# A change to a kernel

A Trainium2 kernel in Tile for eight cores. Each change is traced through the code before it is run; then its result is given, and at the end why.

## The inputs

From the reference program:

~~~python
D_MODEL = 2048
BATCH = 1
SEQ = 256
DEPTH = 2
CTX_LEN = 256
GRID_W = 64
D_MIX = D_MODEL
MLA_HEADS = 8
MLA_NOPE = 128
MLA_ROPE = 64
MLA_V = 128
MLA_W = MLA_HEADS * MLA_V
Q_LORA = 512
KV_LORA = 256
ROPE_THETA = 10000.0
Q_BLOCK = 128
SCALE = (MLA_NOPE + MLA_ROPE) ** -0.5
HY_W = D_MIX - MLA_W
CONV_W = 3
FILT_EMB = 33
FILT_HIDDEN = 64
FILT_TARGET = 1e-2
FILT_FAST_DECAY = 0.3
FILT_SLOW_DECAY = 1.5
EPS = 1e-6
OFF_Q = 0
OFF_KV = OFF_Q + Q_LORA
OFF_KR = OFF_KV + KV_LORA
OFF_GM = OFF_KR + MLA_ROPE
OFF_HY = OFF_GM + MLA_W
OFF_GH = OFF_HY + 3 * HY_W
N_IN = OFF_GH + HY_W
kernel_name = "hymba_mla_hyena_prefix_dit"
F32 = jnp.float32
_drawn_inputs = setup_float32
def setup_float32(seed: int = 0) -> dict:
    key = jax.random.key(0)
    ks = iter(jax.random.split(key, 32))
    def nrm(shape, s):
        return jax.random.normal(next(ks), shape, F32) * s
    def gain(shape):
        return 1.0 + nrm(shape, 0.05)
    return {
        "x": nrm((BATCH, SEQ, D_MODEL), 1.0),
        "c": nrm((BATCH, D_MODEL), 1.0),
        "ctx": nrm((BATCH, CTX_LEN, D_MODEL), 1.0),
        "c_ctx": nrm((D_MODEL,), 1.0),
        "ada_w": nrm((DEPTH, D_MODEL, 3 * D_MODEL), 0.5 * D_MODEL ** -0.5),
        "ada_b": nrm((DEPTH, 3 * D_MODEL), 0.01),
        "pre_g": gain((DEPTH, D_MODEL)),
        "w_in": nrm((DEPTH, D_MODEL, N_IN), D_MODEL ** -0.5),
        "q_norm_g": gain((DEPTH, Q_LORA)),
        "w_uq": nrm((DEPTH, Q_LORA, MLA_HEADS * (MLA_NOPE + MLA_ROPE)), Q_LORA ** -0.5),
        "kv_norm_g": gain((DEPTH, KV_LORA)),
        "w_ukv": nrm((DEPTH, KV_LORA, MLA_HEADS * (MLA_NOPE + MLA_V)), KV_LORA ** -0.5),
        "conv_w": nrm((DEPTH, CONV_W, 3 * HY_W), CONV_W ** -0.5),
        "conv_b": nrm((DEPTH, 3 * HY_W), 0.02),
        "filt_w1": nrm((DEPTH, FILT_EMB, FILT_HIDDEN), FILT_EMB ** -0.5),
        "filt_b1": nrm((DEPTH, FILT_HIDDEN), 0.1),
        "filt_freq": gain((DEPTH, FILT_HIDDEN)),
        "filt_w2": nrm((DEPTH, FILT_HIDDEN, FILT_HIDDEN), FILT_HIDDEN ** -0.5),
        "filt_b2": nrm((DEPTH, FILT_HIDDEN), 0.1),
        "filt_w3": nrm((DEPTH, FILT_HIDDEN, 2 * HY_W), FILT_HIDDEN ** -0.5),
        "hy_D": nrm((DEPTH, HY_W), 1.0),
        "grp_g_mla": gain((DEPTH, MLA_W)),
        "grp_g_hy": gain((DEPTH, HY_W)),
        "w_out": nrm((DEPTH, D_MIX, D_MODEL), D_MIX ** -0.5),
        "post_g": gain((DEPTH, D_MODEL)),
    }
def setup_float32(seed=0):
    import zlib
    import numpy as np
    out = dict(_drawn_inputs(seed))
    spreads = {}
    factors = {'ada_b': 2.745,
     'q_norm_g': 8.0,
     'kv_norm_g': 3.339,
     'conv_b': 5.001,
     'filt_freq': 3.584,
     'grp_g_mla': 3.481,
     'grp_g_hy': 4.139}
    for name, (base, spread) in spreads.items():
        noise = np.random.default_rng([zlib.crc32(name.encode()), seed]).standard_normal(out[name].shape)
        drawn = base * np.exp(spread * noise) if base else spread * noise
        out[name] = __import__('jax').numpy.asarray(drawn.astype(out[name].dtype))
    for name, factor in factors.items():
        out[name] = (out[name] * factor).astype(out[name].dtype)
    return out
def setup_inputs():
    return {k: jnp.asarray(v).astype(jnp.bfloat16) for k, v in setup_float32(0).items()}
~~~

## The kernel

This version passes the check below. Parts that the changes do not touch are left out, as marked.

~~~python
import math
import numpy as np
import ml_dtypes
from concourse import mybir
import concourse.bass as bass
BF = mybir.dt.bfloat16
F32 = mybir.dt.float32
ACTF = mybir.ActivationFunctionType
ALU = mybir.AluOpType
AX = mybir.AxisListType
ALL8 = ("core_a", "core_b", "hbm")
GROUPS = [list(range(8))]
EPS = 1e-6
SCALE = (128 + 64) ** -0.5
def input_shard_spec():
    return {
        "x": (None, None, ALL8),
        "ctx": (None, None, ALL8),
        "w_uq": (None, None, ALL8),
        "w_ukv": (None, None, ALL8),
    }
def _constants():
# ... lines 23 to 37 left out
    C, S = np.cos(ang), np.sin(ang)
# ... lines 39 to 44 left out
    col = np.tile(np.arange(64), rows)
    inv = 10000.0 ** (-np.arange(16) / 16)
    cosT = np.zeros((128, 256))
# ... lines 48 to 54 left out
    L = 256
# ... lines 56 to 67 left out
def kernel(tc, ins, outs):
# ... lines 69 to 77 left out
    with ExitStack() as es:
        pool = es.enter_context(tc.sbuf_pool(name="one", bufs=1))
        wk = es.enter_context(tc.sbuf_pool(name="work", bufs=2))
        psp = es.enter_context(tc.psum_pool(name="ps", bufs=8))
        def ps(shape, dt=F32, name="ps"):
            return psp.tile(shape, dt, name=name, tag="ps")
        def T(shape, dt, name):
            return pool.tile(shape, dt, name=name)
        from contextlib import contextmanager
        class Exchange:
            def __init__(self, cc, dsts):
                self.cc, self.dsts, self.inc = cc, dsts, {}
            def send(self, i, src, **kw):
                self.inc[i] = self.cc.remote_dma_broadcast_einops(self.dsts[i], src, remote_sem=self.cc.sems[i], **kw)
            def wait(self, i):
                self.cc.wait_inc(self.cc.sems[i], self.inc[i], acquire=[self.dsts[i]])
        @contextmanager
        def exchange(dsts):
            with tc.collective(replica_groups=GROUPS, shared_outs=dsts, sems=len(dsts)) as cc:
                yield Exchange(cc, dsts)
        def coll(dst, src, **kw):
            with exchange([dst]) as ex:
                ex.send(0, src, **kw)
                ex.wait(0)
        DEP = mybir.DependencyInfo(mybir.DependencyClass.Sync, mybir.DependencyReason.DATA)
        chain = []
        held = []
        def bulk(out_ap, in_ap):
            d = sp.dma_start(out=out_ap, in_=in_ap)
            if len(chain) >= 4:
                tc.add_manual_dep(d.ins, chain[-4].ins.name, DEP, reason="throttle")
            if held:
                tc.add_manual_dep(d.ins, held.pop().ins.name, DEP, reason="behind an exchange")
            chain.append(d)
        def hold(ins):
            held[:] = [ins]
# ... lines 114 to 120 left out
        def load_ada(l, m, k):
            t = adat[l, m, k] = wk.tile([128, 8, 256], BF, name=f"ada{l}{m}{k}", tag="ada", bufs=8)
            v = ins["ada_w"][l].rearrange("(h k p) (m g) -> h m p k g", p=128, h=2, m=3)
            bulk(t[:], v[k, m][:, :, feat])
# ... lines 125 to 155 left out
        GCOL = {"lora": 0, "x0": 1856, "x1": 2880, "v": 3904, "gh": 4928, "gm": 832}
        win = {}
        def load_win(l, g, c):
            if c == 0:
                win[l, g] = pool.tile([128, 2, 8, 128], BF, name=f"win{l}{g}", tag=f"win{g}")
            v = ins["w_in"][l].rearrange("(h i c p) n -> c h p i n", p=128, h=2, c=2)
            bulk_cols = bass.ds(pid * 128 + GCOL[g], 128)
            for h in range(2):
                bulk(win[l, g][:, c, h * 4:(h + 1) * 4, :], v[c, h][:, :, bulk_cols])
# ... lines 165 to 171 left out
        def load_small(l):
            a = T([128, 4, 192], BF, f"wuq{l}")
            bulk(a[:], ins["w_uq"][l].rearrange("(k p) n -> p k n", p=128))
            b = T([128, 2, 256], BF, f"wukv{l}")
            bulk(b[:], ins["w_ukv"][l].rearrange("(k p) n -> p k n", p=128))
            wuq[l], wukv[l] = a, b
        def load_wout(l):
            t = pool.tile([128, 2, 8, 256], BF, name=f"wout{l}", tag=f"wout{l}")
            v = ins["w_out"][l].rearrange("(g h i p) n -> g h p i n", g=2, h=2, p=128)
            for g in range(2):
                for h in range(2):
                    bulk(t[:, g, h * 4:(h + 1) * 4, :], v[g, h][:, :, feat])
            wout[l] = t
# ... lines 185 to 190 left out
        cosT, sinT = cd[0:64, 2048:2304], cd[0:64, 2304:2560]
# ... lines 192 to 194 left out
        def rsq(dst, src, scale):
            m = wk.tile(list(dst.shape), F32, name="rsm", tag=f"rsm{dst.shape[1]}", bufs=3)
            nc.vector.tensor_scalar(m[:], src, scale, EPS, ALU.mult, ALU.add)
            nc.gpsimd.tensor_tensor(dst, m[:], neghalf[:, 0:dst.shape[1]], ALU.pow)
        epst = T([128, 1], F32, "epst")
        nc.gpsimd.memset(epst[:], EPS)
        def rms_act(src, scale):
            m = wk.tile(list(src.shape), F32, name="rsa", tag=f"rsa{src.shape[1]}", bufs=3)
            nc.scalar.activation(m[:], src, ACTF.Sqrt, bias=epst[:], scale=scale)
            return m
        def rsq_act(dst, src, scale):
            m = rms_act(src, scale)
            if dst.dtype == BF:
                with nc.allow_low_precision(reason="multiplies bf16 rows"):
                    nc.vector.reciprocal(dst, m[:])
            else:
                nc.vector.reciprocal(dst, m[:])
        def load_sqrt():
            m = wk.tile([128, 1], F32, name="rsl", tag="rsl")
            nc.scalar.activation(m[:], epst[:], ACTF.Sqrt)
        def load_exp():
            m = wk.tile([128, 1], F32, name="rsl", tag="rsl")
            nc.scalar.activation(m[:], epst[:], ACTF.Exp)
        def act_copy(dst, src, **kw):
            nc.scalar.activation(dst, src, ACTF.Copy, **kw)
        FP = 520
# ... lines 221 to 223 left out
        EVERY = dict(repeat="R p f -> S p R f")
        def warm(n):
            pt = ps([128, 512], name="pwarm")
            for _ in range(n):
                nc.tensor.matmul(pt[:], idn, xr[:, 0:2, :].rearrange("p a b -> p (a b)"), start=True, stop=True)
        def silu_c():
            cT = ps([128, 32], BF, "cT")
            nc.tensor.transpose(cT[:], cst[:], idn[0:32, 0:32])
            cth = T([128, 32], F32, "cth")
            nc.scalar.activation(cth[:], cT[:], ACTF.Tanh, scale=0.5)
            csil = T([128, 32], F32, "csil")
            nc.vector.scalar_tensor_tensor(csil[:], cth[:], 1.0, cT[:], ALU.add, ALU.mult)
            nc.vector.tensor_scalar(sT[:].rearrange("p k v -> p v k"), csil[:].rearrange("p (v k) -> p v k", v=2), 0.5, None, ALU.mult)
        def col_params():
            pt = ps([128, 2, 10], BF)
            for b in range(2):
                nc.tensor.transpose(pt[:, b, :], crow[:, b * 128:(b + 1) * 128], idn[0:10, 0:10])
            nc.vector.tensor_copy(cpar[:], pt[:])
            for l in range(2):
                one = cpar[:, :, l * 3 + 1]
                nc.vector.tensor_scalar(one, one, 1.0, None, ALU.add)
        def ada_acc(l, m):
            pts = [ps([128, 2], name="pmod") for b in range(2)]
            for k in range(16):
                for b in range(2):
                    nc.tensor.matmul(pts[b][:], adat[l, m, k // 8][:, k % 8, b * 128:(b + 1) * 128], sT[:, k, :], start=(k == 0), stop=(k == 15))
            return pts
        def ada_scale(l, pts=None):
            t = A[l] = T([128, 2, 2], F32, f"A{l}")
            for b, pt in enumerate(pts or ada_acc(l, 1)):
                nc.vector.tensor_scalar(t[:, b], pt[:], cpar[:, b, l * 3 + 1:l * 3 + 2], cpar[:, b, 6 + l:7 + l], ALU.add, ALU.mult)
        def ada_shift(l):
            t = SH[l] = T([128, 2, 2], F32, f"SH{l}")
            for b, pt in enumerate(ada_acc(l, 0)):
                last = nc.vector.tensor_scalar(t[:, b], pt[:], cpar[:, b, l * 3:l * 3 + 1], None, ALU.add)
            return last
        def ada_gate(l, pts=None):
            t = G[l] = T([128, 2, 2], F32, f"G{l}")
            for b, pt in enumerate(pts or ada_acc(l, 2)):
                nc.vector.tensor_scalar(t[:, b], pt[:], cpar[:, b, l * 3 + 2:l * 3 + 3], cpar[:, b, 8 + l:9 + l], ALU.add, ALU.mult)
        def bf_row(r):
            rb = wk.tile([128, r.shape[1]], BF, name="rb", tag="rb", bufs=4)
            nc.vector.tensor_copy(rb[:], r[:])
            return rb[:]
        def token_rows(r, nm):
            nt = r.shape[1]
            rb = r if r.dtype == BF else bf_row(r)
            pt = ps([128, nt * 128], BF, name="row" + nm)
            for t in range(nt):
                nc.tensor.transpose(pt[:, t * 128:(t + 1) * 128], rb[:, t:t + 1].to_broadcast([128, 128]), idn)
            return pt
        def modulate(l, b, src):
            hl = wk.tile([128, 512], BF, name="hxl", tag="hxl")
            nc.vector.tensor_scalar(hl[:, 0:256], src[:, 0:256], A[l][:, b, 0:1], SH[l][:, b, 0:1], ALU.mult, ALU.add)
            modulate.last = nc.scalar.activation(hl[:, 256:512], src[:, 256:512], ACTF.Identity, bias=SH[l][:, b, 1:2], scale=A[l][:, b, 1:2])
            return hl[:]
        def hx_dst(l, c):
            g = hxg[l, c] = pool.tile([128, 8, FP], BF, name=f"hxg{l}{c}", tag=f"hxg{c}")
            return g[:, :, 0:512]
        FP = 520
        def hx_half(c, h):
            g = hxg[1, c, h] = pool.tile([128, 8, 256], BF, name=f"hxh{c}{h}", tag=f"hxg{c}" if h == 0 else f"fg{c}")
            if h == 0:
                hxg[1, c] = g
            return g[:]
        TWO_PI = 2.0 * math.pi
        MAGIC = 1.5 * 2 ** 23
        def range_sin(dst, pre, bcol):
            a = wk.tile([128, 256], F32, name="fa", tag="fa", bufs=1)
            nc.vector.tensor_scalar(a[:], pre, fpT[:, bcol:bcol + 1], fpT[:, 2:3], ALU.add, ALU.mult)
            n = wk.tile([128, 256], F32, name="fn", tag="fn", bufs=1)
            nc.vector.tensor_scalar(n[:], a[:], 1.0 / TWO_PI, MAGIC, ALU.mult, ALU.add)
            nc.vector.tensor_scalar(n[:], n[:], MAGIC, None, ALU.subtract)
            nc.vector.scalar_tensor_tensor(a[:], n[:], -TWO_PI, a[:], ALU.mult, ALU.add)
            nc.vector.tensor_scalar(a[:], a[:], 3.1415925, -3.1415925, ALU.min, ALU.max)
            nc.scalar.activation(dst, a[:], ACTF.Sin)
# ... lines 300 to 307 left out
        def filt_prep():
            pt = ps([128, 3], BF)
            nc.tensor.transpose(pt[:], frow[:], idn[0:3, 0:3])
            nc.vector.tensor_copy(fpT[:], pt[:])
            nc.vector.tensor_copy(w1f[:], fw1[:].rearrange("p l h -> p (l h)"))
        def filt_prep2():
            nc.vector.memset(w2f[:], 0.0)
            for l in range(2):
                nc.vector.tensor_copy(w2f[l * 64:(l + 1) * 64, l * 64:(l + 1) * 64], fw2[l * 64:(l + 1) * 64, :])
        def filt1():
            pt = ps([128, 256])
            nc.tensor.matmul(pt[:], w1f[:], zT[:], start=True, stop=True)
            range_sin(h1[:], pt[:], 0)
        def filt2():
            pt = ps([128, 256])
            nc.tensor.matmul(pt[:], w2f[:], h1[:], start=True, stop=True)
            range_sin(h2[:], pt[:], 1)
        def filt3():
            for l in range(2):
                for t in range(2):
                    pt = ps([128, 256])
                    nc.tensor.matmul(pt[:], h2[l * 64:(l + 1) * 64, t * 128:(t + 1) * 128],
                                     fw3[l * 64:(l + 1) * 64].rearrange("k b c -> k (b c)"), start=True, stop=True)
                    hh = wk.tile([128, 2, 128], F32, name="hh", tag="hh", bufs=2)
                    nc.vector.tensor_tensor(hh[:], pt[:].rearrange("p (b c) -> p b c", b=2), dec[:, t], ALU.mult)
                    nc.vector.tensor_tensor(hs[:, t, l, :], hh[:, 0], hh[:, 1], ALU.add)
                    if t == 0:
                        nc.vector.tensor_tensor(hs[0:1, 0, l, :], hs[0:1, 0, l, :], hyd[:, l, :], ALU.add)
                    nc.vector.tensor_tensor(hd[:, t, l, :], hh[:, 0], hh[:, 1], ALU.subtract)
        def filt4():
            for f in range(4):
                pt = ps([128, 256])
                src = hs if f < 2 else hd
                for t in range(2):
                    nc.tensor.matmul(pt[:], Fw[:, t, f * 128:(f + 1) * 128], src[:, t].rearrange("p l c -> p (l c)"), start=(t == 0), stop=(t == 1))
                act_copy(kf[:, f].rearrange("p l c -> p (l c)"), pt[:], scale=1.0 / 256)
        prmT = T([128, 64], F32, "prmT")
        gg = T([128, 64], F32, "gg")
        lgain = T([128, 2], F32, "lgain")
        def params():
            pt = ps([128, 64], BF)
            nc.tensor.transpose(pt[:], prm[:], idn[0:64, 0:64])
            nc.vector.tensor_copy(prmT[:], pt[:])
            plg = ps([128, 2])
            nc.tensor.matmul(plg[:], prm[:], oh[:], start=True, stop=True)
            nc.vector.tensor_copy(lgain[:], plg[:])
            nc.vector.tensor_scalar(gg[:], prmT[:], 0.5, None, ALU.mult)
        class Layer:
            def __init__(self, l):
                self.l = l
                self.nseg = 2 - l
                self.n = self.nseg * 256
                self.acc = {}
            def proj(self, g, c, part=range(8)):
                n = self.n
                if c == 0 and part[0] == 0:
                    self.acc[g] = ps([128, n], name="p" + g)
                pt, w = self.acc[g], win[self.l, g]
                for kk in part:
                    nc.tensor.matmul(pt[:], w[:, c, kk, :], hxg[self.l, c][:, kk, 0:n],
                                     start=(c == 0 and kk == 0), stop=(c == 1 and kk == 7))
            def lora(self, c, h):
                if c == 0:
                    self.acc["lora", h] = ps([128, 256], name="plora")
                for kk in range(8):
                    rhs = hxg[0, c][:, kk, h * 256:(h + 1) * 256] if self.l == 0 else hxg[1, c, h][:, kk, :]
                    nc.tensor.matmul(self.acc["lora", h][:], win[self.l, "lora"][:, c, kk, :], rhs,
                                     start=(c == 0 and kk == 0), stop=(c == 1 and kk == 7))
            def tok_sums(self, sq, nt):
                pt = ps([128, nt])
                for t in range(nt):
                    nc.tensor.matmul(pt[:, t:t + 1], sq[:, t * 128:(t + 1) * 128], ones[:, 0:1], start=True, stop=True)
                return pt
            def lora_dst(self):
                self.lg = pool.tile([128, 8, FP], BF, name="lg", tag="lg")
                return [self.lg[:, :, 0:256].bitcast(F32), self.lg[:, :, 256:FP].bitcast(F32)]
            def lora_half(self, h):
                l, pl = self.l, self.acc["lora", h]
                if h == 0:
                    self.lst = wk.tile([128, FP], BF, name="lst", tag="lst", bufs=1)
                    self.lsq = wk.tile([128, 512], BF, name="lsq", tag="sq")
                hs_ = slice(h * 256, (h + 1) * 256)
                nc.scalar.activation(self.lsq[:, hs_], pl[:], ACTF.Square)
                nc.vector.tensor_scalar(self.lst[:, hs_], pl[:], lgain[:, l:l + 1], None, ALU.mult)
                return self.lst[:, 0:256].bitcast(F32)
            def lora_tail(self):
                lst = self.lst
                pt = self.tok_sums(self.lsq, 4)
                self.lsent = nc.vector.tensor_copy(lst[:, 512:520].bitcast(F32), pt[:])
                return lst[:, 256:FP].bitcast(F32)
            def conv(self, g):
                l, pt, m = self.l, self.acc[g], {"x0": 0, "x1": 1, "v": 2}[g]
                col = lambda j: prmT[:, l * 9 + j * 3 + m: l * 9 + j * 3 + m + 1]
                b = prmT[:, 18 + l * 3 + m: 19 + l * 3 + m]
                o = wk.tile([128, self.nseg, 256], BF, name=f"cv{g}", tag=f"cv{g}", bufs=1)
                pv = pt[:].rearrange("p (s t) -> p s t", t=256)
                nc.scalar.activation(o[:].rearrange("p s t -> p (s t)"), pt[:], ACTF.Identity, bias=b, scale=col(1))
                nc.vector.scalar_tensor_tensor(o[:, :, 1:256], pv[:, :, 0:255], col(0), o[:, :, 1:256], ALU.mult, ALU.add)
                nc.vector.scalar_tensor_tensor(o[:, :, 0:255], pv[:, :, 1:256], col(2), o[:, :, 0:255], ALU.mult, ALU.add)
                setattr(self, "c" + g, o)
            def mul_u(self):
                self.u = wk.tile([128, self.n], BF, name="u", tag="u", bufs=1)
                flat = lambda t: t[:].rearrange("p s t -> p (s t)")
                nc.vector.tensor_tensor(self.u[:], flat(self.cx1), flat(self.cv), ALU.mult)
            def u_transpose(self):
                put = ps([128, 2, self.nseg, 128], BF)
                for s in range(self.nseg):
                    for t in range(2):
                        nc.tensor.transpose(put[:, t, s, :], self.u[:, s * 256 + t * 128: s * 256 + (t + 1) * 128], idn)
                self.uT = wk.tile([128, 2, self.nseg, 128], BF, name="uT", tag="uT", bufs=1)
                act_copy(self.uT[:], put[:])
            def u_freq(self):
                self.U = wk.tile([128, 4, self.nseg, 128], BF, name="U", tag="U", bufs=1)
                for half in range(2):
                    pU = ps([128, 2, self.nseg, 128])
                    for f2 in range(2):
                        f = half * 2 + f2
                        for t in range(2):
                            nc.tensor.matmul(pU[:, f2].rearrange("p s c -> p (s c)"), Fw[:, t, f * 128:(f + 1) * 128],
                                             self.uT[:, t].rearrange("p s c -> p (s c)"), start=(t == 0), stop=(t == 1))
                    act_copy(self.U[:, half * 2: half * 2 + 2], pU[:])
            def freq_mul(self):
                l, nseg, U = self.l, self.nseg, self.U
                def kb(half):
                    return kf[:, half * 2: half * 2 + 2, l, :].unsqueeze(2).to_broadcast([128, 2, nseg, 128])
                Y = self.Y = wk.tile([128, 4, nseg, 128], BF, name="Y", tag="Y", bufs=1)
                tm = wk.tile([128, 2, nseg, 128], BF, name="tm", tag="tm", bufs=2)
                tm2 = wk.tile([128, 2, nseg, 128], BF, name="tm2", tag="tm", bufs=2)
                nc.vector.tensor_tensor(Y[:, 0:2], U[:, 0:2], kb(0), ALU.mult)
                nc.vector.tensor_tensor(tm[:], U[:, 2:4], kb(1), ALU.mult)
                nc.vector.tensor_tensor(Y[:, 0:2], Y[:, 0:2], tm[:], ALU.subtract)
                yield
                nc.vector.tensor_tensor(Y[:, 2:4], U[:, 0:2], kb(1), ALU.mult)
                nc.vector.tensor_tensor(tm2[:], U[:, 2:4], kb(0), ALU.mult)
                nc.vector.tensor_tensor(Y[:, 2:4], Y[:, 2:4], tm2[:], ALU.add)
                yield
            def y_time(self):
                self.py = ps([128, self.n], name="py")
                for s in range(self.nseg):
                    for f in range(4):
                        nc.tensor.matmul(self.py[:, s * 256:(s + 1) * 256], self.Y[:, f, s, :], Iv[:, f, :], start=(f == 0), stop=(f == 3))
            def gate_act(self, g):
                self.th = wk.tile([128, self.n], BF, name="th", tag="th")
                nc.scalar.activation(self.th[:], self.acc[g][:], ACTF.Tanh, scale=0.5)
            def gate(self, g):
                sg = wk.tile([128, self.n], BF, name="s" + g, tag="s" + g, bufs=1)
                nc.vector.scalar_tensor_tensor(sg[:], self.th[:], 1.0, self.acc[g][:], ALU.add, ALU.mult)
                setattr(self, "s" + g, sg)
            def branch_seg(self, y, sq, src, sg, gcol, cs, own):
                nc.scalar.activation(sq[:, cs], src[:, own], ACTF.Square)
                nc.vector.scalar_tensor_tensor(y[:, cs], src[:, own], gg[:, gcol:gcol + 1], sg[:, cs], ALU.mult, ALU.mult)
            def hy_sums(self):
                self.branch_sums(*self.ht)
            def branch_sums(self, y, sq):
                n, nt = self.n, self.n // 128
                pt = self.tok_sums(sq, nt)
                self.sent = nc.vector.tensor_copy(y[:, n:n + 2 * nt].bitcast(F32), pt[:])
                return y[:, 0:n + 2 * nt].bitcast(F32)
            def branch_tiles(self, nm):
                y = wk.tile([128, FP], BF, name="y" + nm, tag="y" + nm, bufs=1)
                sq = wk.tile([128, self.n], BF, name="q" + nm, tag="sq")
                return y, sq
            def branch_dst(self, nm):
                t = pool.tile([128, 8, FP], BF, name="yg" + nm, tag={"h": "ygh", "m": "lg"}[nm])
                setattr(self, "g" + nm, t)
                return t[:, :, 0:self.n + self.n // 64].bitcast(F32)
            def branch_rstd(self, nm, inverse=True):
                n, nt = self.n, self.n // 128
                st = getattr(self, "g" + nm)[:, :, n:n + 2 * nt].bitcast(F32).rearrange("p r t -> p t r")
                m = wk.tile([128, nt], F32, name=f"sm{nm}", tag=f"sm{nm}", bufs=1)
                nc.vector.tensor_reduce(m[:], st, AX.X, ALU.add)
                if not inverse:
                    return rms_act(m[:], 1.0 / 1024)
                r = wk.tile([128, nt], F32, name=f"sr{nm}", tag=f"sr{nm}", bufs=1)
                rsq_act(r[:], m[:], 1.0 / 1024)
                return r
            def hy_raw(self):
                self.yh = wk.tile([128, self.n], BF, name="yr", tag="yr", bufs=1)
                nc.vector.tensor_tensor(self.yh[:], self.py[:], self.cx0[:].rearrange("p s t -> p (s t)"), ALU.mult)
                self.ht = self.branch_tiles("h")
                nc.scalar.activation(self.ht[1][:], self.yh[:], ACTF.Square)
            def hy_rows(self):
                y, n, l = self.ht[0], self.n, self.l
                self.sent = nc.vector.scalar_tensor_tensor(y[:, 0:n], self.yh[:], gg[:, 26 + l:27 + l], self.sgh[:], ALU.mult, ALU.mult)
                return y[:, 0:n + n // 64].bitcast(F32)
            def mla_seg(self, s):
                if s == 0:
                    self.mt = self.branch_tiles("m")
                cs = slice(s * 256, (s + 1) * 256)
                self.branch_seg(*self.mt, self.po, self.sgm, 24 + self.l, cs, slice(0, 256))
            def mla_rows(self):
                return self.branch_sums(*self.mt)
            def out_cols(self, nm, b, cs=slice(0, 512), mid=None):
                g, w = getattr(self, "g" + nm), wout[self.l][:, 1 if nm == "h" else 0]
                pz = ps([128, cs.stop - cs.start], name="pz" + nm)
                for r in range(8):
                    if r == 3 and mid:
                        mid()
                    nc.tensor.matmul(pz[:], w[:, r, b * 128:(b + 1) * 128], g[:, r, cs], start=(r == 0), stop=(r == 7))
                return pz
            def out_toks(self, nm, t):
                w = wout[self.l][:, 1 if nm == "h" else 0]
                g = getattr(self, "g" + nm)[:, :, t * 128:(t + 1) * 128]
                pz = ps([128, 256], name="pz" + nm)
                for r in range(8):
                    nc.tensor.matmul(pz[:], g[:, r, :], w[:, r, :], start=(r == 0), stop=(r == 7))
                return pz
            def qr_proj(self):
                l, n, lg = self.l, self.n, self.lg
                pqr = ps([64, n], name="pqr")
                for k in range(4):
                    nc.tensor.matmul(pqr[:], wuq[l][:, k, 128:192], lg[:, k, 0:n], start=(k == 0), stop=(k == 3))
                self.qr = wk.tile([64, n], BF, name="qr", tag="qr", bufs=1)
                act_copy(self.qr[:], pqr[:])
            def qn_proj(self):
                l, n, lg = self.l, self.n, self.lg
                pqn = ps([128, n], name="pqn")
                for k in range(4):
                    nc.tensor.matmul(pqn[:], wuq[l][:, k, 0:128], lg[:, k, 0:n], start=(k == 0), stop=(k == 3))
                self.qn = wk.tile([128, n], BF, name="qn", tag="qn", bufs=1)
                act_copy(self.qn[:], pqn[:])
            def stat_rstd(self, src, nt, width, nm):
                m = wk.tile([128, nt], F32, name=f"sm{nm}", tag=f"sm{nm}", bufs=1)
                nc.vector.tensor_reduce(m[:], src, AX.X, ALU.add)
                r = wk.tile([128, nt], F32, name=f"sr{nm}", tag=f"sr{nm}", bufs=1)
                rsq(r[:], m[:], 1.0 / width)
                return r
            def lora_stats(self, nm):
                st = self.lg[:, :, 512:520].bitcast(F32).rearrange("p r t -> p t r")
                if nm == "kv":
                    self.rkv = self.stat_rstd(st[:, :, 4:6], 4, 256, "kv")
                else:
                    self.rq = self.stat_rstd(st[:, :, 0:4], 4, 512, "q")
            def kv_rows(self):
                prk = token_rows(self.rkb, "k")
                self.rkr = wk.tile([128, 512], BF, name="rkr", tag="row", bufs=2)
                act_copy(self.rkr[:], prk[:])
            def rope(self, dst, src):
                pr = ps([64, 256])
                nc.tensor.matmul(pr[:], rot, src, start=True, stop=True)
                rs = wk.tile([64, 256], BF, name="rs", tag="rs")
                nc.vector.tensor_tensor(rs[:], pr[:], sinT, ALU.mult)
                nc.vector.tensor_tensor(dst, src, cosT, ALU.mult)
                nc.vector.tensor_tensor(dst, dst, rs[:], ALU.add)
            def rope_k(self):
                lg = self.lg
                self.kr = wk.tile([64, 512], BF, name="kr", tag="kr", bufs=1)
                act_copy(self.kr[:, 256:512], lg[0:64, 6, 256:512])
                self.rope(self.kr[:, 0:256], lg[0:64, 6, 0:256])
            def rope_q(self):
                self.rope(self.qr[:, 0:256], self.qr[:, 0:256])
            def kv_proj(self):
                l, lg = self.l, self.lg
                self.pkn = ps([128, 512], name="pkn")
                for k in range(2):
                    nc.tensor.matmul(self.pkn[:], wukv[l][:, k, 0:128], lg[:, 4 + k, 0:512], start=(k == 0), stop=(k == 1))
            def v_proj(self):
                l, lg = self.l, self.lg
                self.pvv = ps([128, 4, 128], name="pvv")
                for t in range(4):
                    for k in range(2):
                        nc.tensor.matmul(self.pvv[:, t, :], lg[:, 4 + k, t * 128:(t + 1) * 128], wukv[l][:, k, 128:256], start=(k == 0), stop=(k == 1))
            def kv_scale(self):
                self.kn = wk.tile([128, 512], BF, name="kn", tag="kn", bufs=1)
                nc.vector.tensor_tensor(self.kn[:], self.pkn[:], self.rkr[:], ALU.mult)
            def v_scale(self):
                self.vv = wk.tile([128, 4, 128], BF, name="vv", tag="vv", bufs=1)
                for t in range(4):
                    act_copy(self.vv[:, t, :], self.pvv[:, t, :], scale=self.rkv[:, t:t + 1])
            def scores(self, s):
                k0, nk = (0, 512) if s == 0 else (256, 256)
                res = []
                for qt in range(2):
                    qs = slice(s * 256 + qt * 128, s * 256 + (qt + 1) * 128)
                    rc = self.rq[:, s * 2 + qt:s * 2 + qt + 1]
                    pss = ps([128, nk])
                    nc.tensor.matmul(pss[:], self.qn[:, qs], self.kn[:, k0:k0 + nk], start=True, stop=False)
                    nc.tensor.matmul(pss[:], self.qr[:, qs], self.kr[:, k0:k0 + nk], start=False, stop=True)
                    if s == 0 and qt == 0:
                        nc.vector.tensor_scalar(self.rq[:], self.rq[:], SCALE, None, ALU.mult)
                    mx = wk.tile([128, 1], F32, name="mx", tag="mx", bufs=4)
                    nc.vector.reduce_max(mx[:], pss[:], axis=AX.X)
                    nc.vector.tensor_scalar(mx[:], mx[:], rc, -1.0, ALU.mult, ALU.mult)
                    pe = wk.tile([128, 512], BF, name="pe", tag="pe", bufs=4)
                    sm = wk.tile([128, 1], F32, name="sm", tag="sm", bufs=4)
                    nc.scalar.activation(pe[:, 0:nk], pss[:], ACTF.Exp, bias=mx[:], scale=rc, accum_out=sm[:])
                    res.append((pe, sm))
                return res
            def softmax_div(self, res):
                dgs = []
                for pe, sm in res:
                    nc.vector.reciprocal(sm[:], sm[:])
                    dg = wk.tile([128, 128], BF, name="dg", tag="dg", bufs=4)
                    nc.vector.tensor_scalar(dg[:], idn, sm[:], None, ALU.mult)
                    dgs.append(dg)
                return dgs
            def attend_p(self, s, res, dgs):
                nk = 512 if s == 0 else 256
                pT = self.pT = wk.tile([128, 4, 256], BF, name="pT", tag="pT", bufs=2)
                for kp in range(nk // 256):
                    ptt = ps([128, 2, 256])
                    for k2 in range(2):
                        kt = kp * 2 + k2
                        for qt in range(2):
                            nc.tensor.matmul(ptt[:, k2, qt * 128:(qt + 1) * 128], res[qt][0][:, kt * 128:(kt + 1) * 128], dgs[qt][:], start=True, stop=True)
                    if kp == 0:
                        nc.vector.tensor_copy(pT[:, 0:2, :], ptt[:])
                    else:
                        act_copy(pT[:, 2:4, :], ptt[:])
            def attend_v(self, s):
                k0, nk = (0, 512) if s == 0 else (256, 256)
                self.po = ps([128, 256], name="po")
                for kt in range(nk // 128):
                    nc.tensor.matmul(self.po[:], self.vv[:, k0 // 128 + kt, :], self.pT[:, kt, :], start=(kt == 0), stop=(kt == nk // 128 - 1))
        def accum_sq(dst, src):
            junk = wk.tile([128, 512], BF, name="junk", tag="junk", bufs=1)
            nc.scalar.activation(junk[:, 0:src.shape[1]], src, ACTF.Square, accum_out=dst)
        E = mybir.EngineType
# ... lines 626 to 633 left out
        with exchange([xsg[:], hx_dst(0, 0), hx_dst(0, 1)]) as ex:
# ... lines 635 to 654 left out
            xn = wk.tile([128, 4, 256], BF, name="xn", tag="U", bufs=1)
# ... lines 656 to 665 left out
            for b in range(2):
                hl = wk.tile([128, 512], BF, name="hxl", tag="hxl")
# ... lines 668 to 710 left out
            L = L0
# ... lines 712 to 721 left out
        def body0(L, out_part):
# ... lines 723 to 764 left out
            with exchange([L.branch_dst("m"), L.branch_dst("h")]) as ex:
# ... lines 766 to 775 left out
                ex.send(0, L.mla_rows(), **EVERY)
                L.proj("gh", 0, range(3, 8))
                hold(L.sent)
                L.conv("x0")
                L.proj("gh", 1)
                L.gate_act("gh")
                pm = ada_acc(0, 2), ada_acc(1, 1)
                L.hy_raw()
                L.gate("gh")
                y = L.hy_rows()
                L.hy_sums()
                ex.send(1, y, **EVERY)
                hold(L.sent)
                out_part(ex, pm)
        def body1(L, out_part):
            L.conv("x1")
            L.proj("v", 0, range(5, 8))
            L.proj("v", 1)
            L.proj("gm", 0)
            L.lora_stats("kv")
            L.lora_stats("q")
            L.kv_proj()
            L.conv("v")
            L.rkb = bf_row(L.rkv)
            L.rope_k()
            L.qr_proj()
            L.qn_proj()
            L.rope_q()
            L.kv_rows()
            L.kv_scale()
            L.v_proj()
            L.v_scale()
            L.mul_u()
            L.proj("gm", 1)
            r0 = L.scores(0)
            L.u_transpose()
            L.proj("x0", 0)
            L.u_freq()
            L.gate_act("gm")
            d0 = L.softmax_div(r0)
            fm = L.freq_mul()
            with exchange([L.branch_dst("m"), L.branch_dst("h")]) as ex:
                L.attend_p(0, r0, d0)
                L.gate("gm")
                L.proj("x0", 1, range(4))
                L.attend_v(0)
                next(fm)
                L.proj("x0", 1, range(4, 8))
                L.mla_seg(0)
                ex.send(0, L.mla_rows(), **EVERY)
                next(fm)
                L.proj("gh", 0)
                L.y_time()
                hold(L.sent)
                L.conv("x0")
                L.proj("gh", 1)
                pm = ada_acc(1, 2)
                L.hy_raw()
                L.gate_act("gh")
                L.gate("gh")
                L.hy_sums()
                ex.send(1, L.hy_rows(), **EVERY)
                hold(L.sent)
                out_part(ex, pm)
# ... lines 840 to 843 left out
        def gate_consts():
            nc.vector.memset(gst[:], 1.0)
            nc.vector.tensor_tensor(gst[:, :, :, 1], G[0][:], G[0][:], ALU.mult)
            nc.vector.tensor_copy(gb[:], G[0][:])
            nc.vector.tensor_tensor(ag[:], A[1][:], G[0][:], ALU.mult)
        zm = []
        def out0(ex, pm):
            L = L0
# ... lines 852 to 865 left out
            rmr = wk.tile([128, 512], BF, name="rmr", tag="row", bufs=2)
# ... lines 867 to 869 left out
            for b in range(2):
# ... lines 871 to 874 left out
                t = wk.tile([128, 512], BF, name="zm", tag="zh", bufs=2)
# ... lines 876 to 880 left out
        L = L0
        zs, zqs, xzs = [], [], []
        for b in range(2):
            z = wk.tile([128, 512], BF, name="z", tag="z", bufs=2)
            zq = wk.tile([128, 512], BF, name="zq", tag="zq", bufs=2)
            xz = wk.tile([128, 512], BF, name="xz", tag="xz", bufs=2)
            for cs in ((slice(0, 512),), (slice(0, 256), slice(256, 512)))[b]:
                if b == 0:
                    rhr = wk.tile([128, 512], BF, name="rhr", tag="row", bufs=2)
# ... lines 890 to 911 left out
        with exchange([stg[:]] + [hx_half(c, h) for h in range(2) for c in range(2)] + L1.lora_dst()) as ex:
            ex.send(0, st_[:], **EVERY)
            az = T([128, 2, 512], BF, "az")
            for b in range(2):
                nc.vector.tensor_scalar(az[:, b, 0:256], zs[b][:, 0:256], ag[:, b, 0:1], None, ALU.mult)
                act_copy(az[:, b, 256:512], zs[b][:, 256:512], scale=ag[:, b, 1:2])
            hold(ada_shift(1))
            load_win(1, "gm", 0)
            load_small(1)
            warm(7)
            ex.wait(0)
            sr = T([128, 4, 3], F32, "sr")
            nc.vector.tensor_reduce(sr[:].rearrange("p t q -> p (t q)"), stg[:].rearrange("p r q -> p q r"), AX.X, ALU.add)
            rp = T([128, 4], F32, "rp")
            rsq_act(rp[:], sr[:, :, 0], 1.0 / 2048)
# ... lines 927 to 937 left out
            for h in range(2):
                for b in range(2):
                    hs_ = slice(h * 256, (h + 1) * 256)
                    v = wk.tile([128, 256], BF, name="xv", tag="zq", bufs=2)
                    nc.vector.tensor_tensor(v[:], az[:, b, hs_], prz[:, hs_], ALU.mult)
                    u = wk.tile([128, 256], BF, name="zr", tag="zh", bufs=2)
                    nc.vector.tensor_tensor(u[:], ax[:, b, hs_], prx[:, hs_], ALU.mult)
                    hl = wk.tile([128, 256], BF, name="hlh", tag="hlh", bufs=4)
                    if h == 0:
                        last = nc.vector.scalar_tensor_tensor(hl[:], v[:], SH[1][:, b, 0:1], u[:], ALU.add, ALU.add)
                    else:
                        nc.vector.tensor_tensor(v[:], v[:], u[:], ALU.add)
                        last = nc.scalar.activation(hl[:], v[:], ACTF.Identity, bias=SH[1][:, b, 1:2])
                    ex.send(1 + 2 * h + b, hl[:], **EVERY)
            hold(last)
            load_win(1, "gm", 1)
            load_win(1, "x0", 0)
            L = L1
            gs = []
            for b in range(2):
                g = wk.tile([128, 256], BF, name="zg", tag="zg", bufs=2)
                nc.vector.tensor_scalar(g[:], zs[b][:, 0:256], G[0][:, b, 0:1], None, ALU.mult)
                gs.append(g)
            ex.wait(1)
            L.lora(0, 0)
# ... lines 963 to 969 left out
            for t in range(2):
                nc.vector.scalar_tensor_tensor(x1r[:, t, :], prz2[:, t, :], rp[:, t:t + 1], xr[:, t, :], ALU.mult, ALU.add)
            L.proj("x1", 0)
            ex.wait(3)
            L.lora(0, 1)
            L.proj("x1", 1)
            ex.wait(4)
            L.lora(1, 1)
            L.lora_half(1)
            load_exp()
            L.proj("v", 0, range(5))
            ex.send(6, L.lora_tail(), **EVERY)
            hold(L.lsent)
            for g, c in (("x0", 1), ("gh", 0), ("gh", 1)):
                load_win(1, g, c)
            load_wout(1)
            for k in range(2):
# ... lines 987 to 990 left out
        def gate_row(pg):
            ada_gate(1, pg)
            prg = ps([128, 2, 128])
            for b in range(2):
                dg = wk.tile([128, 128], BF, name="dgg", tag="dg", bufs=4)
                nc.vector.tensor_scalar(dg[:], idn, G[1][:, b, 0:1], None, ALU.mult)
                nc.tensor.matmul(prg[:, b, :], ones, dg[:], start=True, stop=True)
            act_copy(G1[:], prg[:].rearrange("p b f -> p (b f)"))
        zm1 = wk.tile([128, 2, 256], BF, name="zm", tag="zh", bufs=2)
# ... lines 1000 to 1014 left out
        z = wk.tile([128, 2, 256], BF, name="z", tag="z", bufs=2)
        g = wk.tile([128, 2, 256], BF, name="zg2", tag="zg2", bufs=2)
# ... lines 1017 to 1019 left out
        fg = [pool.tile([128, 8, 256], BF, name="fg", tag=f"fg{t}") for t in range(2)]
# ... lines 1021 to 1039 left out
~~~

## The check

Each version is built for the chip and then run in the instruction-level simulator with its race detector on. The run must end, and the outputs must be finite and agree with the reference within bounds. A version can fail by a data race, a semaphore race, a deadlock, NaN or inf, wrong values, a read of memory that it has not written, or a refusal by the build. The simulator fills memory that was never written with NaN and refuses most reads of bytes that still belong to an earlier tile. Tile gives a tile its slot at its first write; tiles of one tag take their slots in the order in which the code first writes them, while other ready work may be reordered; a deadlock over slots is found when the kernel is built.

## Change 1, to the kernel above

~~~diff
--- before.py
+++ after.py
@@ -395,16 +395,22 @@
                 pt = self.tok_sums(self.lsq, 4)
                 self.lsent = nc.vector.tensor_copy(lst[:, 512:520].bitcast(F32), pt[:])
                 return lst[:, 256:FP].bitcast(F32)
+            def conv_act(self, g):
+                l, m = self.l, {"x0": 0, "x1": 1, "v": 2}[g]
+                o = wk.tile([128, self.nseg, 256], BF, name=f"cv{g}", tag=f"cv{g}", bufs=1)
+                nc.scalar.activation(o[:].rearrange("p s t -> p (s t)"), self.acc[g][:], ACTF.Identity,
+                                     bias=prmT[:, 18 + l * 3 + m: 19 + l * 3 + m], scale=prmT[:, l * 9 + 3 + m: l * 9 + 4 + m])
+                setattr(self, "c" + g, o)
+            def conv_tap(self, g, k):
+                l, m, o = self.l, {"x0": 0, "x1": 1, "v": 2}[g], getattr(self, "c" + g)
+                pv = self.acc[g][:].rearrange("p (s t) -> p s t", t=256)
+                w = prmT[:, l * 9 + k * 6 + m: l * 9 + k * 6 + m + 1]
+                src, dst = (slice(0, 255), slice(1, 256)) if k == 0 else (slice(1, 256), slice(0, 255))
+                nc.vector.scalar_tensor_tensor(o[:, :, dst], pv[:, :, src], w, o[:, :, dst], ALU.mult, ALU.add)
             def conv(self, g):
-                l, pt, m = self.l, self.acc[g], {"x0": 0, "x1": 1, "v": 2}[g]
-                col = lambda j: prmT[:, l * 9 + j * 3 + m: l * 9 + j * 3 + m + 1]
-                b = prmT[:, 18 + l * 3 + m: 19 + l * 3 + m]
-                o = wk.tile([128, self.nseg, 256], BF, name=f"cv{g}", tag=f"cv{g}", bufs=1)
-                pv = pt[:].rearrange("p (s t) -> p s t", t=256)
-                nc.scalar.activation(o[:].rearrange("p s t -> p (s t)"), pt[:], ACTF.Identity, bias=b, scale=col(1))
-                nc.vector.scalar_tensor_tensor(o[:, :, 1:256], pv[:, :, 0:255], col(0), o[:, :, 1:256], ALU.mult, ALU.add)
-                nc.vector.scalar_tensor_tensor(o[:, :, 0:255], pv[:, :, 1:256], col(2), o[:, :, 0:255], ALU.mult, ALU.add)
-                setattr(self, "c" + g, o)
+                self.conv_act(g)
+                for k in range(2):
+                    self.conv_tap(g, k)
             def mul_u(self):
                 self.u = wk.tile([128, self.n], BF, name="u", tag="u", bufs=1)
                 flat = lambda t: t[:].rearrange("p s t -> p (s t)")
@@ -426,7 +432,7 @@
                             nc.tensor.matmul(pU[:, f2].rearrange("p s c -> p (s c)"), Fw[:, t, f * 128:(f + 1) * 128],
                                              self.uT[:, t].rearrange("p s c -> p (s c)"), start=(t == 0), stop=(t == 1))
                     act_copy(self.U[:, half * 2: half * 2 + 2], pU[:])
-            def freq_mul(self):
+            def freq_mul(self, im=nc.vector):
                 l, nseg, U = self.l, self.nseg, self.U
                 def kb(half):
                     return kf[:, half * 2: half * 2 + 2, l, :].unsqueeze(2).to_broadcast([128, 2, nseg, 128])
@@ -437,9 +443,9 @@
                 nc.vector.tensor_tensor(tm[:], U[:, 2:4], kb(1), ALU.mult)
                 nc.vector.tensor_tensor(Y[:, 0:2], Y[:, 0:2], tm[:], ALU.subtract)
                 yield
-                nc.vector.tensor_tensor(Y[:, 2:4], U[:, 0:2], kb(1), ALU.mult)
-                nc.vector.tensor_tensor(tm2[:], U[:, 2:4], kb(0), ALU.mult)
-                nc.vector.tensor_tensor(Y[:, 2:4], Y[:, 2:4], tm2[:], ALU.add)
+                im.tensor_tensor(Y[:, 2:4], U[:, 0:2], kb(1), ALU.mult)
+                im.tensor_tensor(tm2[:], U[:, 2:4], kb(0), ALU.mult)
+                im.tensor_tensor(Y[:, 2:4], Y[:, 2:4], tm2[:], ALU.add)
                 yield
             def y_time(self):
                 self.py = ps([128, self.n], name="py")
@@ -545,9 +551,9 @@
             def rope(self, dst, src):
                 pr = ps([64, 256])
                 nc.tensor.matmul(pr[:], rot, src, start=True, stop=True)
+                nc.vector.tensor_tensor(dst, src, cosT, ALU.mult)
                 rs = wk.tile([64, 256], BF, name="rs", tag="rs")
                 nc.vector.tensor_tensor(rs[:], pr[:], sinT, ALU.mult)
-                nc.vector.tensor_tensor(dst, src, cosT, ALU.mult)
                 nc.vector.tensor_tensor(dst, dst, rs[:], ALU.add)
             def rope_k(self):
                 lg = self.lg
@@ -555,7 +561,9 @@
                 act_copy(self.kr[:, 256:512], lg[0:64, 6, 256:512])
                 self.rope(self.kr[:, 0:256], lg[0:64, 6, 0:256])
             def rope_q(self):
-                self.rope(self.qr[:, 0:256], self.qr[:, 0:256])
+                qx = wk.tile([64, 256], BF, name="qx", tag="yr", bufs=1)
+                self.rope(qx[:], self.qr[:, 0:256])
+                self.qx = qx
             def kv_proj(self):
                 l, lg = self.l, self.lg
                 self.pkn = ps([128, 512], name="pkn")
@@ -574,23 +582,28 @@
                 self.vv = wk.tile([128, 4, 128], BF, name="vv", tag="vv", bufs=1)
                 for t in range(4):
                     act_copy(self.vv[:, t, :], self.pvv[:, t, :], scale=self.rkv[:, t:t + 1])
-            def scores(self, s):
+            def scores(self, s, mid=None):
                 k0, nk = (0, 512) if s == 0 else (256, 256)
-                res = []
+                tiles, res = [], []
                 for qt in range(2):
                     qs = slice(s * 256 + qt * 128, s * 256 + (qt + 1) * 128)
-                    rc = self.rq[:, s * 2 + qt:s * 2 + qt + 1]
+                    qr = self.qx[:, qt * 128:(qt + 1) * 128] if s == 0 else self.qr[:, qs]
                     pss = ps([128, nk])
                     nc.tensor.matmul(pss[:], self.qn[:, qs], self.kn[:, k0:k0 + nk], start=True, stop=False)
-                    nc.tensor.matmul(pss[:], self.qr[:, qs], self.kr[:, k0:k0 + nk], start=False, stop=True)
-                    if s == 0 and qt == 0:
-                        nc.vector.tensor_scalar(self.rq[:], self.rq[:], SCALE, None, ALU.mult)
+                    nc.tensor.matmul(pss[:], qr, self.kr[:, k0:k0 + nk], start=False, stop=True)
+                    tiles.append(pss)
+                if s == 0:
+                    nc.vector.tensor_scalar(self.rq[:], self.rq[:], SCALE, None, ALU.mult)
+                if mid:
+                    mid()
+                for qt in range(2):
+                    rc = self.rq[:, s * 2 + qt:s * 2 + qt + 1]
                     mx = wk.tile([128, 1], F32, name="mx", tag="mx", bufs=4)
-                    nc.vector.reduce_max(mx[:], pss[:], axis=AX.X)
+                    nc.vector.reduce_max(mx[:], tiles[qt][:], axis=AX.X)
                     nc.vector.tensor_scalar(mx[:], mx[:], rc, -1.0, ALU.mult, ALU.mult)
                     pe = wk.tile([128, 512], BF, name="pe", tag="pe", bufs=4)
                     sm = wk.tile([128, 1], F32, name="sm", tag="sm", bufs=4)
-                    nc.scalar.activation(pe[:, 0:nk], pss[:], ACTF.Exp, bias=mx[:], scale=rc, accum_out=sm[:])
+                    nc.scalar.activation(pe[:, 0:nk], tiles[qt][:], ACTF.Exp, bias=mx[:], scale=rc, accum_out=sm[:])
                     res.append((pe, sm))
                 return res
             def softmax_div(self, res):
@@ -789,45 +802,46 @@
                 out_part(ex, pm)
         def body1(L, out_part):
             L.conv("x1")
-            L.proj("v", 0, range(5, 8))
+            L.proj("v", 0)
             L.proj("v", 1)
-            L.proj("gm", 0)
             L.lora_stats("kv")
             L.lora_stats("q")
             L.kv_proj()
+            L.qr_proj()
+            L.rope_k()
             L.conv("v")
             L.rkb = bf_row(L.rkv)
-            L.rope_k()
-            L.qr_proj()
+            L.proj("gm", 0)
+            L.kv_rows()
+            L.rope_q()
             L.qn_proj()
-            L.rope_q()
-            L.kv_rows()
             L.kv_scale()
             L.v_proj()
             L.v_scale()
             L.mul_u()
             L.proj("gm", 1)
-            r0 = L.scores(0)
-            L.u_transpose()
+            r0 = L.scores(0, L.u_transpose)
             L.proj("x0", 0)
             L.u_freq()
+            L.proj("x0", 1)
+            L.conv_act("x0")
             L.gate_act("gm")
             d0 = L.softmax_div(r0)
-            fm = L.freq_mul()
+            fm = L.freq_mul(nc.gpsimd)
+            next(fm)
             with exchange([L.branch_dst("m"), L.branch_dst("h")]) as ex:
                 L.attend_p(0, r0, d0)
                 L.gate("gm")
-                L.proj("x0", 1, range(4))
+                L.proj("gh", 0, range(4))
                 L.attend_v(0)
                 next(fm)
-                L.proj("x0", 1, range(4, 8))
+                L.conv_tap("x0", 0)
+                L.proj("gh", 0, range(4, 8))
                 L.mla_seg(0)
+                L.y_time()
                 ex.send(0, L.mla_rows(), **EVERY)
-                next(fm)
-                L.proj("gh", 0)
-                L.y_time()
                 hold(L.sent)
-                L.conv("x0")
+                L.conv_tap("x0", 1)
                 L.proj("gh", 1)
                 pm = ada_acc(1, 2)
                 L.hy_raw()
@@ -918,7 +932,7 @@
             hold(ada_shift(1))
             load_win(1, "gm", 0)
             load_small(1)
-            warm(7)
+            warm(14)
             ex.wait(0)
             sr = T([128, 4, 3], F32, "sr")
             nc.vector.tensor_reduce(sr[:].rearrange("p t q -> p (t q)"), stg[:].rearrange("p r q -> p q r"), AX.X, ALU.add)
@@ -951,7 +965,6 @@
                     ex.send(1 + 2 * h + b, hl[:], **EVERY)
             hold(last)
             load_win(1, "gm", 1)
-            load_win(1, "x0", 0)
             L = L1
             gs = []
             for b in range(2):
@@ -972,15 +985,15 @@
             L.proj("x1", 0)
             ex.wait(3)
             L.lora(0, 1)
-            L.proj("x1", 1)
             ex.wait(4)
             L.lora(1, 1)
             L.lora_half(1)
             load_exp()
-            L.proj("v", 0, range(5))
+            L.proj("x1", 1, range(6))
             ex.send(6, L.lora_tail(), **EVERY)
+            L.proj("x1", 1, range(6, 8))
             hold(L.lsent)
-            for g, c in (("x0", 1), ("gh", 0), ("gh", 1)):
+            for g, c in (("x0", 0), ("x0", 1), ("gh", 0), ("gh", 1)):
                 load_win(1, g, c)
             load_wout(1)
             for k in range(2):
~~~

### Trace

1. The diff, hunk by hunk:
   - `conv` splits into `conv_act` and `conv_tap`. It touches tag `cv{g}` (bufs=1), PSUM `acc[g]` and `prmT` columns.
   - `freq_mul` gains `im=nc.vector`; three operations on Y[:, 2:4] and tm2 use it.
   - `rope` writes `dst` with the cos product before the sin product.
   - `rope_q` writes a new tile `qx` [64,256] BF, tag "yr", bufs=1.
   - `scores` becomes two loops with `mid` between, and reads `qx` for s == 0.
   - `body1` is reordered: proj, rope, x0, gh, `y_time`, sends.
   - `warm(7)` becomes `warm(14)`.
   - `load_win(1, "x0", 0)` moves behind `hold(L.lsent)`.
   - `proj("x1", 1)` splits 6 + 2 around `ex.send(6, ...)`; the early `proj("v", 0, range(5))` goes.

2. Convolution columns. The old taps are col(j) = l*9 + j*3 + m. New scale: l*9 + 3 + m = col(1). Tap k=0: l*9 + m = col(0), src 0:255, dst 1:256. Tap k=1: l*9 + 6 + m = col(2), src 1:256, dst 0:255. For l=1, m=2 these give 14, 11 and 17, as before. The bias is column 18 + l*3 + m, unchanged. `conv` runs act, tap 0, tap 1 in the old order.

3. Can the split x0 convolution be read half done? In body1 `L.proj("x0", 0)` and `L.proj("x0", 1)` finish all 16 matmuls before `conv_act("x0")`. Tap 0 follows `attend_v`, tap 1 follows the first send, and the first reader of `cx0` is `hy_raw`, written later. The tile is a tracked object, so ACT write, DVE update, DVE update, DVE read are ordered by dependency. Both taps read `acc["x0"]`, so its bank stays held until tap 1.

4. `freq_mul(nc.gpsimd)`. A generator runs nothing until the first `next`. The first `next(fm)`, before the exchange, writes Y[:, 0:2] on VectorE. The second, after `attend_v(0)`, writes Y[:, 2:4] on GpSimd. Both precede `y_time`, which reads Y[:, f] for f = 0..3. Is each operand legal there? U, Y and tm2 come from `wk`; `kf` is written by `act_copy` and fed to VectorE as a bf16 multiplier. None of them is a `ps` tile, and the Trainium skill's GPSIMD reference forbids PSUM access. Shapes are [128,2,1,128] with nseg = 1, and `kb` broadcasts over a size-one dimension.

5. Do the three Pool operations race on one another's output? The final add reads Y[:, 2:4] and tm2 at the same partitions that the multiplies wrote. Each core serves its own 16 partitions, so no partition crosses a core; what orders the three operations is that the dependencies are tracked by Tile. The result of an elementwise bf16-output multiply and add is the same arithmetic, fp32 inside, to rounding.

6. `rope` ordering. Formerly `rope_q` was in place, so writing `dst` first would spoil nothing only because the matmul read `src` earlier. Now `dst` is `qx` or `kr[:, 0:256]`, never `src`. The sequence is pr = rot·src, dst = src*cosT, rs = pr*sinT, dst += rs. This matches the old sum. The inputs start at partition 0: qr, lg[0:64], cd[0:64] and qx. No pair of SBUF inputs starts in different quadrants.

7. Who reads the roped query? `scores(0)` takes `self.qx[:, 0:128]` and `[128:256]`, all written by `rope_q`. `scores(1)` has qs 256:384 and 384:512, which rope never touched, so raw `qr` is right. Layer 1 has n = 256 and calls only s = 0. If body0 did not call `rope_q` before `scores(0)`, the name would be missing; those lines are left out, and the old code needed that rotation there too.

8. Slot "yr", bufs=1. Its tiles in each layer are `qx`, then `yh` in `hy_raw`. The last read of `qx` is the second score matmul. In layer 1, `scores` is far ahead of `hy_raw`. In layer 0 the visible tail has `mla_rows` before `hy_raw`, and that needs attention output. Layer 1 `qx` must await layer 0 `yh`, last read by `hy_rows`, which body0 prints before `out_part`. No wait goes backwards. The slot is sized for [128,512] BF by layer 0 `yh`, so `qx` adds no bytes.

9. `scores` as two loops. Both `pss` tiles are now live together, plus `put` from `mid`. `rq` is multiplied by SCALE once at s == 0, before either `mx` uses `rc`; formerly it was likewise scaled before the first use. `mid` is `u_transpose`, which reads `self.u`; `L.mul_u()` stands before it and needs `cx1` and `cv`, both made. `uT` is then written before `u_freq`.

10. PSUM slots, 8, walked through body1 in first-write order. After `conv("x1")`: v (1), pkn (2), pqr (3, freed by its copy), pr (3, freed), conv frees v leaving pkn. Then gm (2), prk (3), pr, pqn (3 each), `kv_scale` frees pkn leaving gm, pvv (2, freed). Then gm, pss, pss, put = 4. After the Exp pair: gm, x0, pU, pU = 4. At `attend_p`: gm, x0, ptt, ptt = 4. `gate` frees gm. Then x0, gh, po = 3; py and the token sums with x0 and gh = 4. At `ada_acc`: gh, py and two pmod = 4. The peak is well under 8, so no slot cycle arises.

11. Data needs in body1. `qr_proj`, `qn_proj`, `kv_proj`, `rope_k`, `v_proj` and the statistics read `lg`, and all stand before `L.branch_dst("m")`, which takes tag "lg" again. `rkb` is set before `kv_rows`; `kr`, `kn`, `qn` and `qx` before `scores`; `vv` before `attend_v`; `th` from `gate_act("gm")` before `gate("gm")`. gh is opened by range(4) with c = 0 and closed by the full `proj("gh", 1)` before `gate_act("gh")`.

12. Does `y_time` ahead of the first send hold it for ever? The PE waits on Pool's Y[:, 2:4], which waits on U, `kf`, slots and Pool's work written ahead of it, the opening of the exchange included. None depends on the send or on what its peers send in this exchange. It costs time only.

13. The exchange before body1. `proj("x1", 1, range(6))` has c = 1, so no new accumulator; kk 0..5 then 6, 7 with stop at 7. `tok_sums` between them has its own tile, hence its own bank, so its start flag clears no x1 bits. The x1 group finishes before `conv("x1")`. Matmuls of v now all run in body1: c = 0 kk 0..7 opens, c = 1 kk 7 closes.

14. Loads. The loop begins with ("x0", 0), which creates win[1,"x0"], then ("x0", 1) fills the rest; both precede body1. `hold(last)` is consumed by gm's first bulk. `hold(L.lsent)` is consumed by the x0 load; `lsent` depends on lora and x1 work, whose weights are not x0. No loop forms. Send and wait indices and counts are untouched in the printed lines. `warm(14)` rewrites one tile with start=True each time.

15. Weighing. No printed line gives a fault. The riskiest new access is `qx` in the shared "yr" slot, closed by `scores(0)` reading it before `hy_raw` writes `yh`; next is the GpSimd half of Y, closed by both `next(fm)` standing before `y_time`. The remaining doubt lies in the hidden part of body0. The forecast is a pass.

Verdict before the run: it passes the check (chance of passing: 90 in 100).

### Result

The version passed the check.

## Why change 1 passed

A near version was refused by the build:

~~~text
ValueError: Not enough space for pool "work" with 91.65625 kb per partition, max_allocated=0 in MemoryType.SB. There was 91.59375 kb per partition left
Pool allocated at kernel.py:91
~~~

From that version to this one:

~~~diff
--- before.py
+++ after.py
@@ -562,5 +562,5 @@
                 self.rope(self.kr[:, 0:256], lg[0:64, 6, 0:256])
             def rope_q(self):
-                qx = wk.tile([64, 256], BF, name="qx", tag="qx", bufs=1)
+                qx = wk.tile([64, 256], BF, name="qx", tag="yr", bufs=1)
                 self.rope(qx[:], self.qr[:, 0:256])
                 self.qx = qx
~~~

The change adds one new tile: the roped query `qx`, [64,256] BF, which is 256 × 2 = 512 bytes per partition. Space was the closest edge.

The near version gave it its own tag, `tag="qx"`. The build refused it: pool "work" needed 91.65625 kb with 91.59375 kb left, 0.0625 kb or 64 bytes too much. The versions differ only in that tag.

With `tag="yr"` the tile shares the slot of `yh` in `hy_raw`. Tiles of one tag share slots sized to the largest. In layer 0 `self.n` is 512, so `yh` already takes 1024 bytes and `qx` adds none. The need falls to 91.15625 kb, 448 bytes under what was left.

Sharing with bufs=1 must also be safe in order. In `body1`, `rope_q` writes `qx`, both query tiles of `scores(0)` read `self.qx`, and only later does `hy_raw` write `yh`. Layer 0's `yh` is last read by `hy_rows`, before layer 1 begins. No printed wait runs backwards. The size rule is the tool's pool rule; the limit comes from the message.

On a chip. No chip run of this version is shown, and a pass in the simulator leaves that open.

The trace in hindsight. The forecast was right. Step 8 decided it: "so `qx` adds no bytes" holds, since 512 bytes fit the 1024-byte slot of layer 0's `yh`, and it gives the order of the slot's users. The trace did not form the pool total, so it did not show how near the limit a separate tag would be: 64 bytes over.

Step 4 calls `kf` "a bf16 multiplier", but its allocation is left out; that was a guess. Step 7 left open whether `body0` calls `rope_q` before `scores(0)`. The pass shows that `body0` makes `qx` before `scores(0)` reads it, and it removes the doubt over the hidden part of `body0` as far as the check goes. It shows that `kf` works as an operand on GpSimd in the simulator, but it does not show its dtype.

To carry over. When a change adds a work tile to a nearly full pool, check whether its tag makes a new slot or shares one already as large. If it shares a bufs=1 slot, check that its last read is written before the next tile's first write, in each layer.
